# A change to a kernel

A Trainium2 kernel in Tile. Each change is traced through the code before it is run; then its result is given, and at the end why.

## The inputs

From the reference program:

~~~python
D_MODEL = 1024
BATCH = 1
SEQ = 128
DEPTH = 2
DEC_BATCH = 1
DEC_SEQ = 512
PAST_LEN = 128
GRID_W = 64
N_BRANCH = 4
BRANCH_W = 512
H_A = 8
N_A = 64
LORA_W = 64
LORA_A = 64
RWKV_GN_EPS = 64e-5
H_B = 8
NOPE = 64
ROPE = 32
VDIM = 64
Q_LORA = 256
KV_LORA = 128
ROPE_BASE = 10000.0
Q_BLOCK = 128
G_C = 4
CHUNK = 128
G_D = 4
NORM_EPS = 1e-6
IN_W = 5728
SHIFT_W = 1728
IN_SPLITS = (512, 1024, 1536, 1600, 1664, 1728, 2240, 2496, 2624, 2656, 3168, 3680, 4192, 4704, 5216)
kernel_name = 'hybrid_rwkv_mla_gmlp_fnet_diffusion_step'
~~~

The reference program's inputs, by name, type and shape:

~~~text
x_prompt: float32 [1, 128, 1024]
x_sample: float32 [1, 512, 1024]
state_rwkv_fwd: float32 [1, 2, 8, 64, 64]
state_rwkv_bwd: float32 [1, 2, 8, 64, 64]
cache_mla_ckv: float32 [1, 2, 128, 128]
cache_mla_krope: float32 [1, 2, 128, 32]
c: float32 [1, 1024]
c_ctx: float32 [1024]
norm_g: float32 [2, 1024]
w_ada: float32 [2, 1024, 3072]
b_ada: float32 [2, 3072]
w_in: float32 [2, 1024, 5728]
shift_mu: float32 [2, 1728]
rwkv_w0: float32 [2, 2, 512]
rwkv_w_up: float32 [2, 2, 64, 512]
rwkv_a0: float32 [2, 2, 512]
rwkv_a_up: float32 [2, 2, 64, 512]
rwkv_k_k: float32 [2, 512]
rwkv_k_a: float32 [2, 512]
rwkv_r_k: float32 [2, 8, 64]
rwkv_ln_g: float32 [2, 512]
rwkv_ln_b: float32 [2, 512]
mla_q_norm: float32 [2, 256]
mla_w_q_up: float32 [2, 256, 768]
mla_kv_norm: float32 [2, 128]
mla_w_kv_up: float32 [2, 128, 1024]
gmlp_ln_g: float32 [2, 512]
gmlp_ln_b: float32 [2, 512]
gmlp_w_s: float32 [2, 4, 128, 128]
gmlp_b_s: float32 [2, 4, 128]
w_branch: float32 [2, 4, 512, 1024]
w_merge: float32 [2, 1024, 4096]
b_merge: float32 [2, 4096]
w_out: float32 [2, 1024, 1024]
final_norm_g: float32 [1024]
~~~

## The kernel

This version passes the check below. Parts that the changes do not touch are left out, as marked.

~~~python
import math
from contextlib import ExitStack, contextmanager
import concourse.bass as bass
import concourse.tile as tile
from concourse import mybir
from concourse._compat import with_exitstack
F32 = mybir.dt.float32
F32R = mybir.dt.float32r
F16 = mybir.dt.float16
AF = mybir.ActivationFunctionType
ALU = mybir.AluOpType
PSUM = bass.MemoryType.PSUM
DRAM = bass.MemoryType.DRAM
AX = mybir.AxisListType
D = 1024
T = 640
TC = 128
TL = 512
# ... lines 19 to 24 stand in the diff
_o = 0
for _n, _c in (("ng", 8), ("bada", 48), ("mu", 14), ("kk", 4), ("ka", 4), ("rk", 4), ("lng", 4), ("lnb", 4),
               ("qn", 2), ("kvn", 1), ("bm", 32), ("wa0", 16)):
# ... lines 28 to 31 left out
C_BLK = 128
# ... lines 33 to 36 left out
C_SEL = C_I64 + 64
NC_ = C_SEL + 2
@with_exitstack
def trunk(ctx: ExitStack, tc: tile.TileContext, A: dict, O: dict, dbg: dict):
    nc = tc.nc
    mm = nc.tensor.matmul
    V, S_, G = nc.vector, nc.scalar, nc.gpsimd
    cst = ctx.enter_context(tc.tile_pool(name="cst", bufs=1))
    lay = ctx.enter_context(tc.tile_pool(name="lay", bufs=2))
    wp = ctx.enter_context(tc.tile_pool(name="wp", bufs=3))
    hp_ = ctx.enter_context(tc.tile_pool(name="hp", bufs=1))
    ev = ctx.enter_context(tc.tile_pool(name="ev", bufs=1))
    dr = ctx.enter_context(tc.tile_pool(name="dr", bufs=1, space=DRAM))
# ... lines 50 to 63 stand in the diff
        while True:
            try:
                next(g)
            except StopIteration as e:
                return e.value
    def mix(main, side, rate):
        owed = 0.0
        for _ in main:
            owed += rate
            while owed >= 1.0:
                next(side, None)
                owed -= 1.0
# ... lines 76 to 78 left out
    blk = con[:, C_BLK:C_BLK + 128]
# ... lines 80 to 82 left out
    i64 = con[:, C_I64:C_I64 + 64]
    sel = con[0:4, C_SEL:C_SEL + 2]
    ones = cst.tile([128, 128], F32, name="ones")
# ... lines 86 to 95 left out
    cond = cst.tile([128, 8, 2], F32, name="cond")
    nc.sync.dma_start(cond, A["cond"])
    cth = cst.tile([128, 8, 2], F32, name="cth")
# ... lines 99 to 104 stand in the diff
    def wload(src, n, leng=None):
        raw = wp.tile([128, 512], F32, tag="wr", name="wr", bufs=3)
        nc.sync.dma_start(raw[:, :n], src)
        hi = wp.tile([128, 512], F32R, tag="wh", name="wh", bufs=3)
        lo = wp.tile([128, 512], F32R, tag="wl", name="wl", bufs=3)
        split(hi[:, :n], lo[:, :n], raw[:, :n], leng)
        return hi, lo
    def dense(src, K, act, step=1):
        ps = dense_ps()
        ahi, alo = act
        for k0 in range(0, K, 4):
            hi, lo = wload(src[:, k0 * 128:(k0 + 4) * 128], 512)
            for k in range(k0, k0 + 4):
                c = slice((k - k0) * 128, (k - k0) * 128 + 128)
                for wt, at, stp in ((hi, ahi, 0), (hi, alo, 1), (lo, ahi, 2)):
                    for b in range(2):
                        mm(ps[:, b, :320], wt[:, c], at(k)[:, b * 320:b * 320 + 320],
                           start=(k == 0 and stp == 0), stop=(k == K - 1 and stp == 2))
                if (k + 1) % step == 0 and k + 1 < K:
                    yield
        return ps[:, :, :320]
    def v2(t):
        return t.rearrange("p (b n) -> p b n", b=2)
    def rsqrt(out, x, n=T):
        t = tmp(n)
        S_.activation(out, x, AF.Abs_reciprocal_sqrt)
# ... lines 131 to 144 stand in the diff
    def layer_params(l):
        vec = lay.tile([128, NV], F32, tag="vec", name="vec")
        nc.sync.dma_start(vec, A["vec"][l])
        def g(n):
# ... lines 149 to 187 stand in the diff
        h_hi = hp_.tile([128, 8, T], F32R, tag="hhi", name="hhi")
        h_lo = hp_.tile([128, 8, T], F32R, tag="hlo", name="hlo")
# ... lines 190 to 199 stand in the diff
            xr = tmp()
            V.tensor_mul(xr, xt[:, k, :], rstd)
            hf = tmp(tag="f")
            for sg, (t0, n, _) in enumerate(SEGS):
                S_.activation(h_hi[:, k, t0:t0 + n], xr[:, t0:t0 + n], AF.Identity,
                              bias=mod[:, k, sg:sg + 1], scale=s1[:, k, sg:sg + 1])
# ... lines 206 to 210 left out
        def win(c, step=1):
            return dense(A["w_in"][l, c], 8, H, step)
        def shifted(c, ps, out):
            z = tmp()
            S_.copy(v2(z), ps)
            s = tmp()
# ... lines 217 to 223 stand in the diff
            S_.activation(v2(th), ps, AF.Tanh, scale=0.5)
            V.scalar_tensor_tensor(v2(th), v2(th), 1.0, ps, op0=ALU.add, op1=ALU.mult)
            return th
        def to_spill(row, src):
            nc.sync.dma_start(spill[l][:, :, row, :].rearrange("c p t -> p c t"),
                              src.rearrange("p (c t) -> p c t", t=64))
        def put_o(n, kc, t):
            nc.sync.dma_start(odr[l][n, kc], t)
        def zget(i):
# ... lines 233 to 268 stand in the diff
                for c in range(4):
                    ps = yield from win(c0 + c)
                    if c0 in (25, 29):
                        z = tmp(tag="f")
                        S_.activation(v2(z), ps, AF.Gelu_apprx_tanh)
                    elif c0 == 37:
                        z = tmp(tag="f")
                        S_.copy(v2(z), ps)
                    else:
# ... lines 278 to 291 stand in the diff
                kr = xa[:, 6:8, :].rearrange("p a t -> p (a t)")[:, 0:768]
                nc.sync.dma_start(kr[64:96, T:768], A["ckrope"][l])
                S_.copy(kr[64:96, 0:TC], z[64:96, 0:TC])
# ... lines 295 to 304 left out
                def normed(cs, gain, n):
                    raw = xa[:, 4:6, :]
                    sq = tmp()
                    for i, c in enumerate(cs):
                        ps = yield from win(c)
                        S_.copy(v2(raw[:, i, :]), ps)
                        s2 = sq if i == 0 else tmp()
                        S_.activation(s2, raw[:, i, :], AF.Square)
# ... lines 313 to 321 stand in the diff
                        V.scalar_tensor_tensor(raw[:, i, :], raw[:, i, :], gain[:, i:i + 1], rs, op0=ALU.mult, op1=ALU.mult)
                    return raw
                ck = yield from normed((14,), p["kvn"], 128)
# ... lines 325 to 331 left out
                q = yield from normed((15, 16), p["qn"], 256)
                q_hi = ap_.tile([128, 2, T], F32R, name="qhi")
                q_lo = ap_.tile([128, 2, T], F32R, name="qlo")
# ... lines 335 to 342 stand in the diff
                        c_h, c_l = ck_hi[:, 128 * tt:128 * tt + 128], ck_lo[:, 128 * tt:128 * tt + 128]
                        mm(ps, c_h, wv_hi[:, 0:256], start=True, stop=False)
                        mm(ps, c_h, wv_lo[:, 0:256], start=False, stop=False)
                        mm(ps, c_l, wv_hi[:, 0:256], start=False, stop=True)
                        S_.copy(v_hi[:, tt, :], ps)
                        V.tensor_sub(v_lo[:, tt, :], ps, v_hi[:, tt, :].bitcast(F32))
                    return v_hi, v_lo
# ... lines 350 to 356 stand in the diff
                    for j in range(2):
                        src = ps[64 * j:64 * j + 64, :, :384]
                        dh = kt_hi[j][0:64, :].rearrange("p (b n) -> p b n", b=2)
                        S_.copy(dh, src)
# ... lines 361 to 367 stand in the diff
                            for i in range(2):
                                mm(ps[:, i, :320], a, b[:, k, i * 320:i * 320 + 320],
                                   start=(k == 0 and stp == 0), stop=(k == 1 and stp == 2))
# ... lines 371 to 378 left out
                    qh_hi = a2.tile([96, T], F32R, tag="qh", name="qhh")
                    qh_lo = a2.tile([96, T], F32R, tag="ql", name="qhl")
                    split(qh_hi, qh_lo, qf)
# ... lines 382 to 388 stand in the diff
                        for i in range(kn // hn):
                            mm(ps[:, i, :hn], a, kk_[:, k0 + i * hn:k0 + i * hn + hn], start=(stp == 0), stop=(stp == 2))
                    sv = ps[:, 0:kn // hn, :hn]
# ... lines 392 to 394 left out
                    pe = a2.tile([128, T], F32, tag="pe", name="pe", bufs=8) if b else a2.tile([128, TC], F32, tag="pc", name="pc")
                    S_.activation(pe[:, 0:kn].rearrange("p (b n) -> p b n", n=hn), sv, AF.Exp, bias=st[:, 1:2], scale=scale,
                                  accum_out=st[:, 2:3])
# ... lines 398 to 404 stand in the diff
                        src = pn[0][:, 0:128] if kt == 0 else pn[1 + b][:, 128 * (kt - 1):128 * kt]
                        nc.tensor.transpose(tp[:, 128 * b:128 * b + 128], src, ident)
                    ph = a2.tile([128, 512], F32R, tag="ph", name="ph")
                    pl = a2.tile([128, 512], F32R, tag="pl", name="pl")
                    w = 128 * n
                    S_.copy(ph[:, 0:w], tp[:, 0:w])
# ... lines 411 to 422 stand in the diff
                    if hd < 8:
# ... lines 424 to 444 stand in the diff
                    ps = yield from win(21 + c)
                    sg = silu2(ps)
# ... lines 447 to 453 stand in the diff
                def t1k(name, shape=(128, 4, 64), dt=F32):
                    return rw.tile(list(shape), dt, tag="t1", name=name, bufs=14)
                def t2k(name, shape):
                    return rw.tile([128] + list(shape), F32, tag="t2", name=name, bufs=8)
                def t05(name):
                    return rw.tile([128, 4, 64], F16, tag="th", name=name, bufs=6)
                def keep(name, shape, dt=F32):
                    return rw.tile([128] + list(shape), dt, tag="k" + name, name=name, bufs=3)
                def b3(ps):
                    return ps[:, 0:256].rearrange("p (a t) -> p a t", t=64)
                def bc(ap, n):
                    return ap[:, None, :].to_broadcast([128, n, ap.shape[-1]])
                def intra(seg, i, d):
                    t0, n, nch = SEGS[seg]
                    c0 = t0 // 64
                    ch = c0 + (i if d == 0 else nch - 1 - i)
                    first = i < nch // 2
                    rk = rw.tile([128, 16, 64], F32, tag="rk", name="rk", bufs=3)
                    nc.sync.dma_start(rk, spill[l][ch])
# ... lines 473 to 491 stand in the diff
                    V.tensor_scalar(lw, thw.rearrange("p a t -> p (a t)"), -0.5 * DECAY, -0.5 * DECAY, op0=ALU.mult, op1=ALU.add)
                    Lc = t1k("Lc", (128, 256))
                    V.tensor_tensor_scan(Lc, smask, lw, 0.0, op0=ALU.mult, op1=ALU.add)
# ... lines 495 to 501 left out
                    PC = keep("PC", (4,))
                    G.tensor_copy(PC, P[:, :, 64])
                    Pi, Pe = P[:, :, 1:65], P[:, :, 0:64]
# ... lines 505 to 517 stand in the diff
                    V.tensor_mul(Ks[:, :, 1, :], kt, IP)
                    V.scalar_tensor_tensor(IP, tha, 1.0, IP, op0=ALU.add, op1=ALU.mult)
                    V.tensor_mul(Ks[:, :, 0, :], IP, inp(3))
# ... lines 521 to 528 left out
                    for hp in range(4):
                        mm(ps[64:128, 128 * hp:128 * hp + 128], vb[:, hp, :], ident, start=True, stop=True)
                    ZZ = keep("ZZ", (4, 2, 64))
                    S_.copy(ZZ[64:128].rearrange("p a b c -> p (a b c)"), ps[64:128, :])
# ... lines 533 to 548 stand in the diff
                        S_.copy(AT[HALF[j]], GK[0:64, j])
                        S_.copy(AT16[HALF[j]], GK[0:64, j])
                    yield
# ... lines 552 to 554 left out
                    KT = keep("KT", (4, 2, 64))
                    S_.copy(KT.rearrange("p a b c -> p (a b c)"), ps)
                    yield
                    XZ = t1k("XZ", (128, 2, 4, 64), F16)
                    ps = bank1()
                    for u, j in units:
                        rr = HALF[j]
# ... lines 562 to 567 left out
                    for lev in range(1, 6):
# ... lines 569 to 576 left out
                        for u, j in units:
                            rr = HALF[j]
# ... lines 579 to 581 left out
                        XZ = t1k("XZ", (128, 2, 4, 64), F16) if lev < 5 else t2k("XZf", (2, 4, 64))
                        V.tensor_add(XZ.rearrange("p x a t -> p (x a t)"), old.rearrange("p x a t -> p (x a t)"), ps)
                        yield
                    Dm = t1k("Dm")
                    G.tensor_sub(Dm, bc(i64, 4), XZ[:, 0])
                    ps = bank1()
                    for u, j in units:
                        rr = HALF[j]
                        mm(ps[rr, 64 * u:64 * u + 64], AT[rr, u, :], XZ[rr, 0, u, :], start=True, stop=True)
                    V.tensor_add(Dm, Dm, b3(ps))
                    yield
# ... lines 593 to 602 stand in the diff
                    for u, j in units:
                        mm(ps[HALF[j], 64 * u:64 * u + 64], GK[hi_, j, u, :], ZZ[hi_, u, j, :], start=True, stop=True)
                    RV = keep("RV", (4, 64))
                    S_.copy(RV, b3(ps))
                    return Qs, ZZ, GR, Z1, RV, KT, PC, ch, first
                def chain(it, d, St):
                    Qs, ZZ, GR, Z1, RV, KT, PC, ch, first = it
                    ps = bank1()
                    for u, j in units:
                        rr = HALF[j]
# ... lines 613 to 678 left out
        def gmlp():
            with tc.tile_pool(name=f"cd{l}", bufs=1) as c1, tc.tile_pool(name=f"ce{l}", bufs=2) as c2:
                vg = c1.tile([128, 4, T], F32, name="vg")
                for c in range(4):
                    nc.sync.dma_start(vg[:, c, :], zdr[l][16 + c])
                gg = c1.tile([128, 2, 512], F32, name="gg")
                nc.sync.dma_start(gg, A["gmlp_ln"][l].partition_broadcast(128))
                bs = c1.tile([128, 4, 128], F32, name="bs")
                nc.sync.dma_start(bs, A["gmlp_bs"][l].partition_broadcast(128))
                ws = c1.tile([128, 4, 128], F32, name="ws")
                nc.sync.dma_start(ws, A["gmlp_ws"][l])
                mx = c1.tile([128, 4, T], F32, name="mx")
                st = c1.tile([128, 5, 2], F32, name="st")
                vt = c1.tile([128, 5, 512], F32, name="vt")
                for tt in range(5):
                    tp = bank1()
                    for c in range(4):
                        nc.tensor.transpose(tp[:, 128 * c:128 * c + 128], vg[:, c, 128 * tt:128 * tt + 128], ident)
                    bst = c2.tile([128, 6], F32, tag="bst", name="bst")
                    V.bn_stats(bst, tp)
                    V.bn_aggr(st[:, tt, :], bst)
                    S_.copy(vt[:, tt, :], tp)
                    yield
                rs = c1.tile([128, 5], F32, name="rs")
                x5 = c1.tile([128, 5], F32, name="x5")
                V.tensor_scalar_add(x5, st[:, :, 1], 1e-5)
                rsqrt(rs, x5, 5)
                yield
                for tt in range(5):
                    V.tensor_scalar(vt[:, tt, :], vt[:, tt, :], st[:, tt, 0:1], rs[:, tt:tt + 1], op0=ALU.subtract, op1=ALU.mult)
                    V.tensor_mul(vt[:, tt, :], vt[:, tt, :], gg[:, 0, :])
                    V.tensor_add(vt[:, tt, :], vt[:, tt, :], gg[:, 1, :])
                    yield
                    ps = bank1()
                    for c in range(4):
                        mm(ps[:, 128 * c:128 * c + 128], vt[:, tt, 128 * c:128 * c + 128], ws[:, c, :], start=True, stop=True)
                    V.tensor_add(mx[:, :, 128 * tt:128 * tt + 128], ps.rearrange("p (c t) -> p c t", c=4), bs)
                    yield
                for c in range(4):
                    u = zget(12 + c)
                    V.tensor_mul(u, u, mx[:, c, :])
                    sg = zget(4 + c)
                    V.scalar_tensor_tensor(sg, sg, 0.5, u, op0=ALU.mult, op1=ALU.mult)
                    put_o(2, c, sg)
                    yield
        def fourier():
            with tc.tile_pool(name=f"fd{l}", bufs=1) as c1, tc.tile_pool(name=f"fe{l}", bufs=2) as c2:
# ... lines 726 to 735 left out
                for g in range(4):
                    fz = zget(20 + g)
                    f_hi = c1.tile([128, T], F32R, tag="fh", name="fh")
                    f_lo = c1.tile([128, T], F32R, tag="fl", name="fl")
# ... lines 740 to 753 left out
                    def pos(tts, oe, ne, od, nd):
                        pse = (bank1(), bank1())
                        for half, (o, n) in enumerate(((oe, ne), (od, nd))):
                            for i, tt in enumerate(tts):
                                a, b = (x[:, tt, 128 * half:128 * half + 128] for x in (ab_hi, ab_lo))
                                fh, fl = (x[:, o + i * n:o + i * n + n] for x in (ft_hi, ft_lo))
# ... lines 760 to 766 left out
                    for t0, n, tts, oe, ne, od, nd in ((0, TC, (0,), oEc, 66, oDc, 64), (TC, TL, (1, 2, 3, 4), oE, 258, oD, 256)):
                        e, dd = pos(tts, oe, ne, od, nd)
# ... lines 769 to 771 left out
                        V.tensor_add(yv[:, t0 + m + 1:t0 + n][:, ::-1], e[:, 1:m], dd[:, 0:m - 1])
                        yield
                    sg = zget(8 + g)
# ... lines 775 to 805 stand in the diff
                    V.scalar_tensor_tensor(sg, sg, 0.5, yc, op0=ALU.mult, op1=ALU.mult)
                    put_o(0, c, sg)
                    yield
        def load_o(m1, n):
            hi, lo = [], []
# ... lines 811 to 814 left out
                a = m1.tile([128, T], F32R, tag="ob", name="ohi", bufs=12)
                b = m1.tile([128, T], F32R, tag="ob", name="olo", bufs=12)
# ... lines 817 to 820 left out
        def merge(m1, mg, n, first):
            o = load_o(m1, n)
            for m in range(8):
# ... lines 824 to 829 left out
                else:
                    V.scalar_tensor_tensor(v2(gt), v2(gt), 1.0, ps, op0=ALU.add, op1=ALU.mult)
                    G.tensor_add(mg[:, m, :], mg[:, m, :], gt)
# ... lines 833 to 863 stand in the diff
                run(merge(m1, mg, n, False))
# ... lines 865 to 876 stand in the diff
            acc = xpool.tile([128, T], F32, tag="acc", name="acc")
# ... lines 878 to 884 stand in the diff
                if l + 1 < L:
                    nc.sync.dma_start(xdr[m], xn[:, m, :])
# ... lines 887 to 890 left out
    def square_acc(acc, x, first):
        if first:
            S_.activation(acc, x, AF.Square)
        else:
            sq = tmp()
            S_.activation(sq, x, AF.Square)
            V.tensor_add(acc, acc, sq)
    psum_l = ctx.enter_context(ExitStack())
# ... lines 899 to 901 left out
    acc = xpool.tile([128, T], F32, tag="acc", name="acc0")
    for k in range(8):
        nc.scalar.dma_start(xt[:, k, :], A["x"][k])
    run(ada(0, 0, 4))
    for k in range(8):
# ... lines 907 to 916 stand in the diff
        o = tmp(tag="f")
        V.scalar_tensor_tensor(o, xt[:, k, :], fng[:, k:k + 1], rstd, op0=ALU.mult, op1=ALU.mult)
        nc.sync.dma_start(O["y"][k], o)
def _layout(i):
# ... lines 921 to 924 left out
    def ktile(w, m):
        K, M = w.shape
# ... lines 927 to 933 left out
    nm = ["r", "k", "v", "wdf", "wdb", "ad", "ga", "qd", "kvd", "kr", "gb", "u", "vc", "gc", "f", "gd"]
    c = {n: np.arange(sp[j], sp[j + 1]) for j, n in enumerate(nm)}
    swap = np.arange(32) ^ 1
    cols = np.concatenate([c["r"], c["k"], c["v"], c["wdf"], c["wdb"], c["ad"], c["kr"], c["kr"][swap], c["kvd"], c["qd"],
# ... lines 938 to 944 left out
    a["w_out"] = np.stack([ktile(i["w_out"][l], 128) for l in range(L)])
# ... lines 946 to 950 left out
    a["cckv"] = np.ascontiguousarray(i["cache_mla_ckv"][0].transpose(0, 2, 1))
    a["ckrope"] = np.ascontiguousarray(i["cache_mla_krope"][0].transpose(0, 2, 1))
# ... lines 953 to 960 stand in the diff
    vec = np.zeros((L, 128, NV), f)
    for l in range(L):
# ... lines 963 to 996 left out
    row = np.repeat(np.arange(TL // 64, dtype=f), 64)
# ... lines 998 to 1008 left out
    ch = np.arange(128)
# ... lines 1010 to 1024 left out
    A = {k: nc.dram_tensor(f"in_{k}", v.shape, mb.dt.from_np(v.dtype), kind="ExternalInput").ap() for k, v in arrays.items()}
# ... lines 1026 to 1035 left out
    return tuple(np.ascontiguousarray(o) for o in outs)
# ... lines 1037 to 1044 left out
~~~

## The check

Each version is built for the chip and then run in the instruction-level simulator with its race detector on. The run must end, and the outputs must be finite and agree with the reference within bounds. A version can fail by a data race, a semaphore race, a deadlock, NaN or inf, wrong values, a read of memory that it has not written, or a refusal by the build. The simulator fills memory that was never written with NaN and refuses most reads of bytes that still belong to an earlier tile. Tile gives a tile its slot at its first write; tiles of one tag take their slots in the order in which the code first writes them, while other ready work may be reordered; a deadlock over slots is found when the kernel is built.

## Change 1, to the kernel above

~~~diff
--- before.py
+++ after.py
@@ -19,6 +19,8 @@
 L = 2
 NORM_EPS = 1e-6
 GN_EPS = 64e-5
+RATE_A = 1.2
+RATE_R = 1.2
 DECAY = math.exp(-0.5)
 SEGS = ((0, TC, 2), (TC, TL, 8))
 VEC = {}
@@ -50,14 +52,18 @@
     xpool = ctx.enter_context(tc.tile_pool(name="xp", bufs=1))
     cur = {}
     @contextmanager
-    def banks(nd, nm):
-        with tc.tile_pool(name="pd", bufs=nd, space=PSUM) as a, tc.tile_pool(name="pm", bufs=nm, space=PSUM) as b:
-            cur["d"], cur["m"] = a, b
+    def banks(nd, nm, ns=0, no=0):
+        with ExitStack() as es:
+            for key, n in (("d", nd), ("m", nm), ("s", ns), ("o", no)):
+                if n:
+                    cur[key] = es.enter_context(tc.tile_pool(name="p" + key, bufs=n, space=PSUM))
             yield
     def bank1():
         return cur["m"].tile([128, 512], F32, tag="m1", name="m1")
     def dense_ps():
         return cur["d"].tile([128, 2, 512], F32, tag="d", name="dps")
+    def score_ps():
+        return cur["s"].tile([128, 2, 512], F32, tag="s", name="sps")
     def tmp(n=T, tag="t"):
         return ev.tile([128, T], F32, tag=tag, name=tag, bufs=5 if tag == "t" else 2)[:, :n]
     def run(g):
@@ -99,6 +105,9 @@
     S_.activation(cth, cond, AF.Tanh, scale=0.5)
     V.scalar_tensor_tensor(cth, cth, 1.0, cond, op0=ALU.add, op1=ALU.mult)
     V.tensor_scalar_mul(cth, cth, 0.5)
+    condS = cst.tile([128, 8, 4], F32R, name="condS")
+    V.tensor_copy(condS[:, :, 0:2], cth)
+    V.tensor_sub(condS[:, :, 2:4], cth, condS[:, :, 0:2].bitcast(F32))
     def split(hi, lo, src, leng=None):
         S_.copy(hi, src)
         (leng or G).tensor_sub(lo, src, hi.bitcast(F32))
@@ -131,14 +140,18 @@
         V.tensor_mul(t, out, out)
         V.scalar_tensor_tensor(t, t, -0.5, x, op0=ALU.mult, op1=ALU.mult)
         V.scalar_tensor_tensor(out, t, 1.5, out, op0=ALU.add, op1=ALU.mult)
-    def colsum(ps, lhs, rhs, first=True, last=True):
+    def colsum(lhs, rhs, use):
         for b in range(2):
-            mm(ps[:, b, :320], lhs, rhs[:, b * 320:b * 320 + 320], start=first, stop=last)
+            ps = bank1()[:, :320]
+            cols = slice(b * 320, b * 320 + 320)
+            mm(ps, lhs, rhs[:, cols], start=True, stop=True)
+            use(cols, ps)
     def tap(name, ap):
         if name in dbg:
             nc.sync.dma_start(dbg[name], ap)
     spill = [dr.tile([10, 128, 16, 64], F32, name=f"spill{l}") for l in range(L)]
     odr = [dr.tile([4, 4, 128, T], F32, name=f"odr{l}") for l in range(L)]
+    thdr = [dr.tile([10, 128, 16, 64], F32, name=f"thdr{l}") for l in range(L)]
     zdr = [dr.tile([24, 128, T], F32, name=f"zdr{l}") for l in range(L)]
     xdr = dr.tile([8, 128, T], F32, name="xdr")
     lp = {}
@@ -149,39 +162,35 @@
             o, c = VEC[n]
             return vec[:, o:o + c]
         p = {n: g(n) for n in VEC}
-        d = lay.tile([128, 14 + 14 + 4 + 8 + 32], F32, tag="der", name="der")
+        d = lay.tile([128, 14 + 14 + 4 + 4 + 32 + 16], F32, tag="der", name="der")
         V.tensor_scalar(d[:, 0:14], p["mu"], -1.0, 1.0, op0=ALU.mult, op1=ALU.add)
         V.tensor_scalar_mul(d[:, 14:28], p["mu"], 0.5)
         V.tensor_scalar_mul(d[:, 28:32], p["kk"], -0.5)
-        for dd in range(2):
-            V.tensor_scalar_mul(d[:, 32 + 4 * dd:36 + 4 * dd], p["ka"], 0.5)
-        V.tensor_scalar_mul(d[:, 40:72], p["bm"], 0.5)
-        p["omu"], p["hmu"], p["kkn"], p["kah"], p["bmh"] = d[:, 0:14], d[:, 14:28], d[:, 28:32], d[:, 32:40], d[:, 40:72]
+        V.tensor_scalar_mul(d[:, 32:36], p["ka"], 0.5)
+        V.tensor_scalar_mul(d[:, 36:68], p["bm"], 0.5)
+        V.tensor_scalar_mul(d[:, 68:84], p["wa0"], 0.5)
+        p["omu"], p["hmu"], p["kkn"], p["kah"], p["bmh"], p["wah"] = (
+            d[:, 0:14], d[:, 14:28], d[:, 28:32], d[:, 32:36], d[:, 36:68], d[:, 68:84])
         p["mod"] = lay.tile([128, 24, 2], F32, tag="mod", name="mod")
         lp[l] = p
     def ada(l, n0, n1):
         p = lp[l]
-        with tc.tile_pool(name=f"ada{l}_{n0}", bufs=1) as ap_:
-            condS = ap_.tile([128, 8, 128], F32R, name="condS")
-            G.memset(condS.bitcast(F32), 0.0)
-            V.tensor_copy(condS[:, :, 0:2], cth)
-            V.tensor_sub(condS[:, :, 2:4], cth, condS[:, :, 0:2].bitcast(F32))
-            tps = bank1()
-            for n in range(n0, n1):
-                ps = bank1()
-                for k in range(8):
-                    hi, lo = wload(A["w_ada"][l, n, k // 2, :, 512 * (k % 2):512 * (k % 2) + 512], 512, V if l == 0 else None)
-                    mm(ps, condS[:, k, :], hi, start=(k == 0), stop=False)
-                    mm(ps, condS[:, k, :], lo, start=False, stop=(k == 7))
-                    if k % 2:
-                        yield
-                row = tmp(512)[0:4, :]
-                S_.copy(row, ps[0:4, :])
-                for q in range(4):
-                    c = (n - n0) * 4 + q
-                    mm(tps[:, 2 * c:2 * c + 2], row[:, 128 * q:128 * q + 128], sel, start=True, stop=True)
-            a, b = n0 * 4, n1 * 4
-            V.tensor_add(p["mod"][:, a:b, :].rearrange("p m s -> p (m s)"), tps[:, 0:2 * (b - a)], p["bada"][:, 2 * a:2 * b])
+        tps = bank1()
+        for n in range(n0, n1):
+            ps = bank1()
+            for k in range(8):
+                hi, lo = wload(A["w_ada"][l, n, k // 2, :, 512 * (k % 2):512 * (k % 2) + 512], 512, V if l == 0 else None)
+                mm(ps[0:4, :], condS[:, k, :], hi, start=(k == 0), stop=False)
+                mm(ps[0:4, :], condS[:, k, :], lo, start=False, stop=(k == 7))
+                if k % 2:
+                    yield
+            row = tmp(512)[0:4, :]
+            S_.copy(row, ps[0:4, :])
+            for q in range(4):
+                c = (n - n0) * 4 + q
+                mm(tps[:, 2 * c:2 * c + 2], row[:, 128 * q:128 * q + 128], sel, start=True, stop=True)
+        a, b = n0 * 4, n1 * 4
+        V.tensor_add(p["mod"][:, a:b, :].rearrange("p m s -> p (m s)"), tps[:, 0:2 * (b - a)], p["bada"][:, 2 * a:2 * b])
     def layer(l, xt, acc):
         p = lp[l]
         mod = p["mod"]
@@ -190,10 +199,8 @@
         s1 = lay.tile([128, 8, 2], F32, tag="s1", name="s1")
         V.scalar_tensor_tensor(s1, mod[:, 8:16, :], 1.0, p["ng"][:, :, None].to_broadcast([128, 8, 2]),
                                op0=ALU.add, op1=ALU.mult)
-        ps = dense_ps()
-        colsum(ps, ones, acc)
         xm = tmp()
-        V.tensor_scalar(v2(xm), ps[:, :, :320], 1.0 / D, NORM_EPS, op0=ALU.mult, op1=ALU.add)
+        colsum(ones, acc, lambda c, ps: V.tensor_scalar(xm[:, c], ps, 1.0 / D, NORM_EPS, op0=ALU.mult, op1=ALU.add))
         rstd = tmp()
         rsqrt(rstd, xm)
         for k in range(8):
@@ -217,7 +224,7 @@
             V.tensor_add(s[:, 1:T - 1], z[:, 0:T - 2], z[:, 2:T])
             G.tensor_copy(s[:, 0:T:TC][:, 0:2], z[:, 1:T:TC][:, 0:2])
             G.tensor_copy(s[:, TC - 1:T:TL], z[:, TC - 2:T - 1:TL])
-            S_.mul(v2(z), ps, p["omu"][:, c:c + 1])
+            S_.mul(z, z, p["omu"][:, c:c + 1])
             V.scalar_tensor_tensor(out, s, p["hmu"][:, c:c + 1], z, op0=ALU.mult, op1=ALU.add)
         def silu2(ps, tag="t"):
             th = tmp(tag=tag)
@@ -233,36 +240,56 @@
             t = tmp()
             nc.sync.dma_start(t, zdr[l][i])
             return t
-        def proj_rkv():
-            with tc.tile_pool(name=f"kk{l}", bufs=2) as kp:
-                for c in range(4):
-                    ps = yield from win(4 + c)
-                    k = kp.tile([128, T], F32, tag="k", name="k")
-                    shifted(4 + c, ps, k)
-                    to_spill(4 + c, k)
-                    sq = tmp()
-                    S_.activation(sq, k, AF.Square, scale=p["kk"][:, c:c + 1])
-                    n2 = dense_ps()
-                    colsum(n2, blk, sq)
-                    V.tensor_scalar_max(v2(sq), n2[:, :, :320], 1e-24)
-                    rn = tmp()
-                    rsqrt(rn, sq)
-                    kh = kp.tile([128, T], F32, tag="kh", name="kh")
-                    V.scalar_tensor_tensor(kh, k, p["kkn"][:, c:c + 1], rn, op0=ALU.mult, op1=ALU.mult)
-                    to_spill(12 + c, kh)
-                    yield
-                for c in (0, 1, 2, 3, 8, 9, 10, 11):
-                    ps = yield from win(c)
-                    z = kp.tile([128, T], F32, tag="k", name="rv")
-                    shifted(c, ps, z)
-                    to_spill(c, z)
-                    yield
-                ps = yield from win(12)
-                z = kp.tile([128, T], F32, tag="k", name="wd")
-                shifted(12, ps, z)
-                S_.activation(TW[0:64, :], z[0:64, :], AF.Tanh)
+        def low_rank(kp, src, w):
+            for d in range(2):
+                x2 = kp.tile([128, T], F32R, tag="x2", name="x2")
+                t = tmp()[0:64, :]
+                fn = (AF.Tanh, AF.Copy)[w]
+                row = 64 if (d == 1 and w == 0) else 0
                 for t0, n, _ in SEGS:
-                    S_.activation(TW[64:128, t0:t0 + n][:, ::-1], z[64:128, t0:t0 + n], AF.Tanh)
+                    o = t[:, t0:t0 + n]
+                    S_.activation(o if d == 0 else o[:, ::-1], src[row:row + 64, t0:t0 + n], fn)
+                S_.copy(x2[0:64, :], t)
+                V.tensor_sub(x2[64:128, :], t, x2[0:64, :].bitcast(F32))
+                hi, lo = wload(A["lora_up"][l, d, w], 512)
+                yield
+                for hp in range(4):
+                    ps = dense_ps()
+                    c = slice(128 * hp, 128 * hp + 128)
+                    for b in range(2):
+                        mm(ps[:, b, :320], hi[:, c], x2[:, 320 * b:320 * b + 320], start=True, stop=False)
+                        mm(ps[:, b, :320], lo[0:64, c], x2[0:64, 320 * b:320 * b + 320], start=False, stop=True)
+                    row = 8 * d + 4 * w + hp
+                    th = tmp()
+                    S_.activation(v2(th), ps[:, :, :320], AF.Tanh, scale=0.5, bias=p["wah"][:, row:row + 1])
+                    nc.sync.dma_start(thdr[l][:, :, row, :].rearrange("c p t -> p c t"), th.rearrange("p (c t) -> p c t", t=64))
+                    yield
+        def proj_rkv(kp):
+            def unit(c, k, sq):
+                rn = tmp()
+                colsum(blk, sq, lambda q, ps: V.tensor_scalar_max(sq[:, q], ps, 1e-24))
+                rsqrt(rn, sq)
+                kh = kp.tile([128, T], F32, tag="kh", name="kh", bufs=1)
+                V.scalar_tensor_tensor(kh, k, p["kkn"][:, c:c + 1], rn, op0=ALU.mult, op1=ALU.mult)
+                to_spill(12 + c, kh)
+            ps = yield from win(12)
+            z = kp.tile([128, T], F32, tag="k", name="wd")
+            shifted(12, ps, z)
+            yield
+            yield from low_rank(kp, z, 0)
+            late = None
+            for c in (4, 5, 6, 7, 0, 1, 2, 3, 8, 9, 10, 11):
+                ps = yield from win(c)
+                z = kp.tile([128, T], F32, tag="k", name="rkv")
+                shifted(c, ps, z)
+                to_spill(c, z)
+                if late is not None:
+                    unit(*late)
+                    late = None
+                if 4 <= c < 8:
+                    sq = kp.tile([128, T], F32, tag="sq", name="sq")
+                    S_.activation(sq, z, AF.Square, scale=p["kk"][:, c - 4:c - 3])
+                    late = (c - 4, z, sq)
                 yield
         def fill():
             for base, c0 in ((16, 29), (20, 37), (12, 25), (4, 33), (8, 41), (0, 17)):
@@ -278,14 +305,12 @@
                         z = silu2(ps, "f")
                     nc.sync.dma_start(zdr[l][base + c], z)
                     yield
-        def attention():
+        def attention(kp, heads_begin):
             with tc.tile_pool(name=f"at{l}", bufs=1) as ap_, tc.tile_pool(name=f"a2{l}", bufs=2) as a2:
                 ps = yield from win(13)
-                z = tmp()
+                z = kp.tile([128, T], F32, tag="k", name="z13")
                 shifted(13, ps, z)
-                S_.copy(AD[0:64, :], z[0:64, :])
-                for t0, n, _ in SEGS:
-                    S_.copy(AD[64:128, t0:t0 + n][:, ::-1], z[0:64, t0:t0 + n])
+                yield from low_rank(kp, z, 1)
                 nc.sync.dma_start(O["krope"][l], z[64:96, 0:TC])
                 xa = xpool.tile([128, 8, T], F32, tag="x", name="xa")
                 att = xa[:, 0:4, :]
@@ -313,9 +338,7 @@
                         if i:
                             V.tensor_add(sq, sq, s2)
                         yield
-                    sps = dense_ps()
-                    colsum(sps, ones, sq)
-                    V.tensor_scalar(v2(sq), sps[:, :, :320], 1.0 / n, NORM_EPS, op0=ALU.mult, op1=ALU.add)
+                    colsum(ones, sq, lambda q, ps: V.tensor_scalar(sq[:, q], ps, 1.0 / n, NORM_EPS, op0=ALU.mult, op1=ALU.add))
                     rs = tmp()
                     rsqrt(rs, sq)
                     for i in range(len(cs)):
@@ -335,8 +358,8 @@
                 for i in range(2):
                     split(q_hi[:, i, :], q_lo[:, i, :], q[:, i, :], V)
                 def values(vhalf):
-                    v_hi = a2.tile([128, 6, 256], F32R, tag="vhi", name="vhi")
-                    v_lo = a2.tile([128, 6, 256], F32R, tag="vlo", name="vlo")
+                    v_hi = a2.tile([128, 6, 256], F32R, tag="vhi", name="vhi", bufs=1)
+                    v_lo = a2.tile([128, 6, 256], F32R, tag="vlo", name="vlo", bufs=1)
                     wv_hi, wv_lo = wload(A["w_v"][l, :, 256 * vhalf:256 * vhalf + 256], 256)
                     for tt in range(6):
                         ps = bank1()[:, 0:256]
@@ -350,7 +373,7 @@
                 scale = 96.0 ** -0.5
                 def keys(pr):
                     wk_hi, wk_lo = wload(A["w_k"][l, pr], 128)
-                    ps = dense_ps()
+                    ps = score_ps()
                     for a, b, stp in ((wk_hi, ck_hi, 0), (wk_hi, ck_lo, 1), (wk_lo, ck_hi, 2)):
                         for i in range(2):
                             mm(ps[:, i, :384], a[:, 0:128], b[:, i * 384:i * 384 + 384], start=(stp == 0), stop=(stp == 2))
@@ -361,7 +384,7 @@
                         V.tensor_sub(kt_lo[j][0:64, :].rearrange("p (b n) -> p b n", b=2), src, dh.bitcast(F32))
                 def queries(hd):
                     wq_hi, wq_lo = wload(A["w_q"][l, hd], 256)
-                    ps = dense_ps()
+                    ps = score_ps()
                     for k in range(2):
                         w1, w2 = wq_hi[:, 128 * k:128 * k + 128], wq_lo[:, 128 * k:128 * k + 128]
                         for a, b, stp in ((w1, q_hi, 0), (w1, q_lo, 1), (w2, q_hi, 2)):
@@ -382,7 +405,7 @@
                     return qh_hi, qh_lo
                 def scores(j, qh, b):
                     k0, kn = (0, TC) if b == 0 else (TC, T)
-                    ps = dense_ps()
+                    ps = score_ps()
                     hn = kn if b == 0 else 320
                     qa, qb = (t[:, 128 * b:128 * b + 128] for t in qh)
                     for a, kk_, stp in ((qa, kt_hi[j], 0), (qa, kt_lo[j], 1), (qb, kt_hi[j], 2)):
@@ -398,7 +421,7 @@
                     V.reciprocal(st[:, 3:4], st[:, 2:3])
                     (V if b % 2 else G).tensor_scalar_mul(pe[:, 0:kn], pe[:, 0:kn], st[:, 3:4])
                     return pe
-                def weighted(pn, vv, pr, j, o, kt):
+                def weighted(pn, vv, pr, j, kt, o):
                     n = 1 if kt == 0 else 4
                     tp = bank1()
                     for b in range(n):
@@ -411,12 +434,19 @@
                     V.tensor_sub(pl[:, 0:w], tp[:, 0:w], ph[:, 0:w].bitcast(F32))
                     vc0 = 128 * (pr % 2)
                     vh, vl = (t[:, kt, vc0:vc0 + 128] for t in vv)
-                    out = o[:, 0, 0:TC] if kt == 0 else o[:, 1, :]
+                    if kt == 0:
+                        oc = bank1()
+                    out = oc[:, 0:TC] if kt == 0 else o
                     first, last = kt < 2, kt in (0, 5)
                     mm(out, vh, ph[:, 0:w], start=first, stop=False)
                     mm(out, vl, ph[:, 0:w], start=False, stop=False)
                     mm(out, vh, pl[:, 0:w], start=False, stop=last)
+                    if last:
+                        r = slice(64 * j, 64 * j + 64)
+                        S_.copy(att[r, pr, 0:TC] if kt == 0 else att[r, pr, TC:T], out[r, :])
                 prev = None
+                yield
+                heads_begin()
                 vals = None
                 for hd in range(9):
                     pr, j = hd // 2, hd % 2
@@ -424,21 +454,19 @@
                         if j == 0:
                             keys(pr)
                         qh = queries(hd)
-                        if hd % 4 == 0:
-                            vals = values(hd // 4)
+                        if hd == 0:
+                            vals = values(0)
                     pn = []
                     if prev is not None:
-                        o = dense_ps()
+                        o = cur["o"].tile([128, 512], F32, tag="o", name="ops")
                     for b in range(6):
                         if hd < 8 and b < 5:
                             pn.append(scores(j, qh, b))
                         if prev is not None:
-                            weighted(prev[0], prev[1], prev[2], prev[3], o, b)
+                            weighted(*prev, b, o)
                         yield
-                    if prev is not None:
-                        r = slice(64 * prev[3], 64 * prev[3] + 64)
-                        S_.copy(att[r, prev[2], 0:TC], o[r, 0, 0:TC])
-                        S_.copy(att[r, prev[2], TC:T], o[r, 1, :])
+                    if hd == 4:
+                        vals = values(1)
                     prev = (pn, vals, pr, j)
                 tap(f"att{l}", att)
                 for c in range(4):
@@ -447,7 +475,7 @@
                     V.scalar_tensor_tensor(sg, sg, 0.5, att[:, c, :], op0=ALU.mult, op1=ALU.mult)
                     put_o(1, c, sg)
                     yield
-        def recurrence(y, ksum):
+        def recurrence(y):
             with tc.tile_pool(name=f"rw{l}", bufs=1) as rw:
                 units = [(u, j) for u in range(4) for j in range(2)]
                 HALF = (slice(0, 64), slice(64, 128))
@@ -473,19 +501,8 @@
                     def inp(kind):
                         a = rk[:, 4 * kind:4 * kind + 4, :]
                         return a if d == 0 else a[:, :, ::-1]
-                    ps = bank1()
-                    tcol = slice(t0 + 64 * i, t0 + 64 * i + 64)
-                    rr = HALF[d]
-                    for w in range(2):
-                        src = (TW, AD)[w]
-                        for hp in range(4):
-                            o = 256 * w + 64 * hp
-                            mm(ps[:, o:o + 64], lup[rr, w, 128 * hp:128 * hp + 128], src[rr, tcol], start=True, stop=True)
-                    yield
                     th = t2k("th", (8, 64))
-                    V.tensor_add(th, ps.rearrange("p (a t) -> p a t", t=64),
-                                 p["wa0"][:, 8 * d:8 * d + 8, None].to_broadcast([128, 8, 64]))
-                    S_.activation(th, th, AF.Tanh, scale=0.5)
+                    nc.sync.dma_start(th, thdr[l][c0 + i][:, 8 * d:8 * d + 8, :])
                     yield
                     thw, tha = th[:, 0:4, :], th[:, 4:8, :]
                     lw = t1k("lw", (128, 256))
@@ -505,13 +522,6 @@
                     kt = t1k("kt")
                     V.scalar_tensor_tensor(kt, tha, -1.0, p["kah"][:, 0:4, None].to_broadcast([128, 4, 64]), op0=ALU.add, op1=ALU.mult)
                     V.scalar_tensor_tensor(kt, kt, 1.0, inp(1), op0=ALU.add, op1=ALU.mult)
-                    dst = ksum[:, :, 64 * ch:64 * ch + 64]
-                    if d == 1:
-                        dst = dst[:, :, ::-1]
-                    if first:
-                        G.tensor_copy(dst, kt)
-                    else:
-                        G.tensor_add(dst, dst, kt)
                     yield
                     Ks = t2k("Ks", (4, 2, 64))
                     Qs = keep("Qs", (4, 2, 64))
@@ -533,16 +543,16 @@
                     yield
                     GK = t2k("GK", (2, 4, 64))
                     GR = keep("GR", (2, 4, 64))
-                    for j in range(2):
+                    gps = (bank1(), bank1())
+                    for u, j in units:
                         rr = HALF[j]
-                        ps = bank1()
-                        for u in range(4):
-                            mm(ps[:, 128 * u:128 * u + 128], Ks[rr, u].rearrange("p a t -> p (a t)"),
-                               Qs[rr, u].rearrange("p a t -> p (a t)"), start=True, stop=True)
-                        p8 = ps.rearrange("p (a t) -> p a t", t=128)
-                        for x, gx in enumerate((GK, GR)):
+                        mm(gps[j][:, 128 * u:128 * u + 128], Ks[rr, u].rearrange("p a t -> p (a t)"),
+                           Qs[rr, u].rearrange("p a t -> p (a t)"), start=True, stop=True)
+                    for x, gx in enumerate((GK, GR)):
+                        for j in range(2):
+                            p8 = gps[j].rearrange("p (a t) -> p a t", t=128)
                             V.tensor_mul(gx[:, j], p8[:, :, 64 * x:64 * x + 64], bc(maskG[:, 64 * x:64 * x + 64], 4))
-                        yield
+                    yield
                     AT = t1k("AT")
                     AT16 = t05("AT16")
                     for j in range(2):
@@ -593,10 +603,9 @@
                     ps = bank1()
                     for u, j in units:
                         rr = HALF[j]
-                        mm(ps[rr, 64 * u:64 * u + 64], XZ[rr, 0, u, :], i64[rr, :], start=True, stop=False)
-                        mm(ps[rr, 64 * u:64 * u + 64], Dm[rr, u, :], XZ[rr, 1, u, :], start=False, stop=True)
+                        mm(ps[rr, 64 * u:64 * u + 64], Dm[rr, u, :], XZ[rr, 1, u, :], start=True, stop=True)
                     Z1 = keep("Z1", (4, 64))
-                    S_.copy(Z1, b3(ps))
+                    V.tensor_add(Z1, XZ[:, 1], b3(ps))
                     yield
                     ps = bank1()
                     hi_ = HALF[1]
@@ -775,31 +784,31 @@
                     V.scalar_tensor_tensor(sg, sg, 0.5, yv, op0=ALU.mult, op1=ALU.mult)
                     put_o(3, g, sg)
                     yield
-        def rec_out(y, ksum):
+        def rec_out(y):
             with tc.tile_pool(name=f"gn{l}", bufs=2) as gp:
                 for c in range(4):
-                    ps = dense_ps()
-                    colsum(ps, blk, y[:, c, :])
+                    rv = gp.tile([128, 5, T], F32, tag="rv", name="rv")
+                    for i, (src, row) in enumerate(((spill, c), (spill, 8 + c), (spill, 4 + c), (thdr, 4 + c), (thdr, 12 + c))):
+                        nc.sync.dma_start(rv[:, i, :].rearrange("p (c t) -> p c t", t=64), src[l][:, :, row, :].rearrange("c p t -> p c t"))
                     yc = tmp()
-                    V.scalar_tensor_tensor(v2(yc), ps[:, :, :320], -1.0 / 64, v2(y[:, c, :]), op0=ALU.mult, op1=ALU.add)
+                    colsum(blk, y[:, c, :],
+                           lambda q, ps: V.scalar_tensor_tensor(yc[:, q], ps, -1.0 / 64, y[:, c, q], op0=ALU.mult, op1=ALU.add))
                     sq = tmp()
                     S_.activation(sq, yc, AF.Square)
                     yield
-                    ps = dense_ps()
-                    colsum(ps, blk, sq)
-                    V.tensor_scalar(v2(sq), ps[:, :, :320], 1.0 / 64, GN_EPS, op0=ALU.mult, op1=ALU.add)
+                    colsum(blk, sq, lambda q, ps: V.tensor_scalar(sq[:, q], ps, 1.0 / 64, GN_EPS, op0=ALU.mult, op1=ALU.add))
                     rs = tmp()
                     rsqrt(rs, sq)
                     yield
                     V.tensor_mul(yc, yc, rs)
                     V.tensor_scalar(yc, yc, p["lng"][:, c:c + 1], p["lnb"][:, c:c + 1], op0=ALU.mult, op1=ALU.add)
-                    rv = gp.tile([128, 2, T], F32, tag="rv", name="rv")
-                    for i, row in enumerate((c, 8 + c)):
-                        nc.sync.dma_start(rv[:, i, :].rearrange("p (c t) -> p c t", t=64), spill[l][:, :, row, :].rearrange("c p t -> p c t"))
-                    V.scalar_tensor_tensor(rv[:, 0, :], rv[:, 0, :], p["rk"][:, c:c + 1], ksum[:, c, :], op0=ALU.mult, op1=ALU.mult)
-                    ps = dense_ps()
-                    colsum(ps, blk, rv[:, 0, :])
-                    V.tensor_mul(v2(rv[:, 1, :]), v2(rv[:, 1, :]), ps[:, :, :320])
+                    ks = rv[:, 3, :]
+                    for t0, n, _ in SEGS:
+                        V.tensor_add(ks[:, t0:t0 + n], ks[:, t0:t0 + n], rv[:, 4, t0:t0 + n][:, ::-1])
+                    V.tensor_scalar(ks, ks, -2.0, p["kah"][:, c:c + 1], op0=ALU.add, op1=ALU.mult)
+                    V.scalar_tensor_tensor(ks, ks, 2.0, rv[:, 2, :], op0=ALU.add, op1=ALU.mult)
+                    V.scalar_tensor_tensor(ks, rv[:, 0, :], p["rk"][:, c:c + 1], ks, op0=ALU.mult, op1=ALU.mult)
+                    colsum(blk, ks, lambda q, ps: V.tensor_mul(rv[:, 1, q], rv[:, 1, q], ps))
                     V.tensor_add(yc, yc, rv[:, 1, :])
                     yield
                     sg = zget(c)
@@ -833,31 +842,31 @@
                 yield
         def seq(*gs):
             for g in gs:
-                yield from g
-        with tc.tile_pool(name=f"rwk{l}", bufs=1) as rw_keep:
-            lup = rw_keep.tile([128, 2, 512], F32, name="lup")
-            nc.sync.dma_start(lup, A["lora_up"][l])
-            TW = rw_keep.tile([128, T], F32, name="TW")
-            AD = rw_keep.tile([128, T], F32, name="AD")
-            run(proj_rkv())
-            if l == 0:
-                run(ada(0, 4, 6))
+                for _ in g:
+                    yield
+        def attention_psum():
             psum_l.close()
-            psum_l.enter_context(banks(3, 2))
-            fl = fill()
-            mix(attention(), fl, 0.8)
+            psum_l.enter_context(banks(1, 3, 1, 1))
+        fl = fill()
+        with tc.tile_pool(name=f"kk{l}", bufs=2) as kp:
+            rkv = proj_rkv(kp)
             psum_l.close()
-            psum_l.enter_context(banks(2, 4))
-            yk = xpool.tile([128, 8, T], F32, tag="x", name="yk")
-            y, ksum = yk[:, 0:4, :], yk[:, 4:8, :]
-            mix(recurrence(y, ksum), fl, 1.0)
-            run(fl)
-            tap(f"y{l}", y)
+            psum_l.enter_context(banks(2, 2, 1))
+            gate = ada(0, 4, 6) if l == 0 else iter(())
+            mix(attention(kp, attention_psum), seq(rkv, gate, fl), RATE_A)
+            for _ in seq(rkv, gate):
+                pass
+        psum_l.close()
+        psum_l.enter_context(banks(2, 4))
+        y = xpool.tile([128, 8, T], F32, tag="x", name="yk")[:, 0:4, :]
+        mix(recurrence(y), fl, RATE_R)
+        run(fl)
+        tap(f"y{l}", y)
         if l + 1 < L:
             layer_params(l + 1)
         with tc.tile_pool(name=f"mg{l}", bufs=1) as m1:
             mg = m1.tile([128, 8, T], F32, name="mg")
-            side = seq(gmlp(), fourier(), rec_out(y, ksum))
+            side = seq(gmlp(), fourier(), rec_out(y))
             mix(merge(m1, mg, 1, True), side, 1.0)
             run(side)
             for n in (2, 3, 0):
@@ -865,12 +874,10 @@
             tap(f"mg{l}", mg)
             gh = lay.tile([128, 8, 2], F32, tag="gh", name="gh")
             V.tensor_scalar_mul(gh, mod[:, 16:24, :], 0.5)
-            mh = [m1.tile([128, T], F32R, tag="ob", name=f"mh{i}", bufs=12) if i < 6 else None for i in range(8)]
-            mh = [t if t is not None else m1.tile([128, T], F32R, tag="mx", name=f"mh{i}", bufs=4) for i, t in enumerate(mh)]
-            ml = [m1.tile([128, T], F32R, tag="ob", name=f"ml{i}", bufs=12) if i < 6 else None for i in range(8)]
-            ml = [t if t is not None else m1.tile([128, T], F32R, tag="mx", name=f"ml{i}", bufs=4) for i, t in enumerate(ml)]
+            mh = hp_.tile([128, 8, T], F32R, tag="hhi", name="mh")
+            ml = hp_.tile([128, 8, T], F32R, tag="hlo", name="ml")
             for k in range(8):
-                split(mh[k], ml[k], mg[:, k, :], V)
+                split(mh[:, k, :], ml[:, k, :], mg[:, k, :], V)
             if l + 1 < L:
                 run(ada(l + 1, 0, 4))
             xn = xpool.tile([128, 8, T], F32, tag="x", name="xn")
@@ -878,7 +885,7 @@
             for m in range(8):
                 xo = tmp()
                 nc.sync.dma_start(xo, A["x"][m] if l == 0 else xdr[m])
-                ps = run(dense(A["w_out"][l, m], 8, (lambda k: mh[k], lambda k: ml[k])))
+                ps = run(dense(A["w_out"][l, m], 8, (lambda k: mh[:, k, :], lambda k: ml[:, k, :])))
                 for sg, b, o, a, n in ((0, 0, 0, 0, TC), (1, 0, TC, TC, 192), (1, 1, 0, 320, 320)):
                     V.scalar_tensor_tensor(xn[:, m, a:a + n], ps[:, b, o:o + n], gh[:, m, sg:sg + 1], xo[:, a:a + n],
                                            op0=ALU.mult, op1=ALU.add)
@@ -907,10 +914,8 @@
         square_acc(acc, xt[:, k, :], k == 0)
     for l in range(L):
         xt, acc = layer(l, xt, acc)
-    ps = dense_ps()
-    colsum(ps, ones, acc)
     xm = tmp()
-    V.tensor_scalar(v2(xm), ps[:, :, :320], 1.0 / D, NORM_EPS, op0=ALU.mult, op1=ALU.add)
+    colsum(ones, acc, lambda c, ps: V.tensor_scalar(xm[:, c], ps, 1.0 / D, NORM_EPS, op0=ALU.mult, op1=ALU.add))
     rstd = tmp()
     rsqrt(rstd, xm)
     for k in range(8):
@@ -953,8 +958,8 @@
     st = np.stack([i["state_rwkv_fwd"][0], i["state_rwkv_bwd"][0]], 1)
     st = st.transpose(0, 1, 2, 4, 3).reshape(L, 2, 4, 128, 64)
     a["state"] = np.ascontiguousarray(st.transpose(0, 3, 1, 2, 4).reshape(L, 128, 8, 64))
-    a["lora_up"] = np.ascontiguousarray(
-        np.stack([i["rwkv_w_up"], i["rwkv_a_up"]], 3).reshape(L, 128, 2, 512))
+    up = np.stack([i["rwkv_w_up"], i["rwkv_a_up"]], 2)
+    a["lora_up"] = np.concatenate([up, up], 3)
     a["gmlp_ln"] = np.stack([i["gmlp_ln_g"], i["gmlp_ln_b"]], 1)
     a["gmlp_bs"] = np.ascontiguousarray(i["gmlp_b_s"])
     a["gmlp_ws"] = np.ascontiguousarray(i["gmlp_w_s"].transpose(0, 3, 1, 2))
~~~

### Trace

1. The hunks, in order.
- Rate constants; `banks` gains PSUM pools "s" and "o"; `score_ps`.
- `condS` becomes a global `[128, 8, 4]` F32R tile. `ada` writes `ps[0:4, :]` and loses the memset.
- `colsum` uses two `bank1()` tiles and a callback; `thdr` DRAM tiles; `der` grows to 84 columns with `wah`.
- `shifted` scales `z` in place.
- New `low_rank` (tag `x2`, `thdr`); `proj_rkv` defers `unit` by one trip (tags `k`, `sq`, `kh`).
- `attention`: `z13` in tag `k`; `vhi`/`vlo` at one slot; `score_ps`; `weighted` evacuates itself; `heads_begin()`; `values(1)` moved.
- `recurrence`: `th` from `thdr`; `ksum` gone; `gps` pair; `Z1` by an add.
- `rec_out` rebuilds `ks`.
- Schedule: `attention` mixed with `seq(rkv, gate, fl)`; `mh`/`ml` in tags `hhi`/`hlo`; `lora_up` relaid.

2. PSUM totals. `banks(2, 2, 1)` is 4+2+2 = 8 banks, `banks(1, 3, 1, 1)` is 2+3+2+1 = 8, `banks(2, 4)` is 8. The Trainium skill, "PSUM — Partial Sum Buffer", gives 8 banks per partition, so all fit exactly.

3. Does tag `k` (pool `bufs=2`) survive the interleave? `dense` with K=8, step=1 yields 7 times. Main steps 1-7 are `win(13)`; step 8 writes `z13` and reaches the first yield of `low_rank(kp, z, 1)`. Side steps after main step n number about 1.2n: 8 after step 7, so `wd` was written first, at side step 8. Both slots are now live.
- Side `low_rank`: steps 9-13 (d=0), 14-18 (d=1); `wd` is last read at step 14.
- Side steps 19-25 are `win(4)`; step 26 makes the third `k` tile and takes the slot of `wd`.
- The fourth comes at side step 34, after main step 29 (34.8).
- `z13` is read at main steps 8 and 13, and at step 18 by the `O["krope"]` DMA and `S_.copy(kr[64:96, 0:TC], z[64:96, 0:TC])`. Lines 295 to 304 are left out; the old `z` was a rotating `tmp()`.
The printed reads precede step 29, which closes the question.

4. The deferred `unit`. At c=5 the live `k` tiles are c=4 and c=5. `unit(0, k, sq)` runs after `shifted(5, ...)` and before c=6 allocates. The last one, for c=7, runs on the c=0 trip. `sq` has two slots and one pending tile. `p["kk"][:, c - 4:c - 3]` covers 0..3, and `to_spill(12 + c, kh)` rows 12..15 as before. Two slots suffice.

5. Tag `x2` (2 slots). Allocations come at main 8, side 9, main 13, side 14. Main's first is last read at main step 12, ahead of main 13. Side's first is last read at side step 13 (after main 11), and side 14 follows main 12, so the true order is main 8, side 9, side 14, main 13. Side 14 reuses side 9's slot, whose last matmul is side step 13, issued before it. Main 13 reuses main 8's slot, last read at main step 12. No cycle forms.

6. Tags `wh`/`wl` (3 slots). A pair is held across yields by both generators. Main's `low_rank` pair lives over steps 8-12; the side loads at 9 and, after main 12, at 14. The pair of step 13 lives to 17; the side loads at 19, after main 16. In `dense` a pair lives 4 steps, about 5 steps of the other generator, with at most two loads there when the other is in `dense` or `low_rank` too. The third slot absorbs this. In `keys` and `queries` a load is consumed without a printed yield.

7. Pool "d" with two slots: each generator holds one `dense_ps()` and consumes it right after return, before any yield. One slot each.

8. Does `heads_begin()` close the PSUM pools while the side holds an open accumulator? Main steps: 7, then 10 for `low_rank` (17), `normed((14,))` 7+1 (25), `normed((15, 16))` 16 (41), then the `yield` before `heads_begin()` (42). Yields in left-out lines 295-304 and 325-331 are not known. After main 42 the side has run floor(50.4) = 50 steps; the float sum near 50.4 is not at a boundary. Side trips end at 26, 34, 42, 50. Step 50 is the end of the c=7 trip: `shifted` has consumed `ps`, and `late` holds only SBUF tiles. On the printed count the switch falls on a clean boundary. This alignment is fragile, and holds on the printed count only.

9. After the switch "d" has one slot, used by the side alone until the closing `win(21 + c)`. If the side is mid-`win` then, main's `dense_ps()` would need the held slot. On the printed yields, heads take 9×6 = 54 steps, main 43-96, so the side stands at floor(115.2) = 115. `proj_rkv` ends at 18+96 = 114.
- l=0: step 115 is the first `ada(0, 4, 6)` step. It holds `tps` and `ps` in "m" (3 slots) and no dense slot. It has 8 yields, side 115-122; step 123 finishes it and enters `fill`'s first `win`. Main's `win(21)` runs steps 97-103, consumed in step 104; the side count after 103 is floor(123.6) = 123.
- So side step 123 opens `dense_ps()` while main's accumulator is unconsumed.

10. Is that a cycle? After step 103 main has issued k=0..6; k=7 is issued in step 104. Side step 123 issues its k=0 matmuls into a new tag "d" tile before that. Main's tile is released by `silu2(ps)` in step 104, which needs main's k=7 matmuls; these use main's second weight pair, already loaded, so they are ready work that may be reordered ahead. Main then opens `win(22)` in step 105, corrected: step 104 ends at the loop's `yield`. Its tile queues behind the side's tile in first-write order, which is released only at side step 130.

11. Side step 124 follows main 104, 125 follows 105, 126-127 follow 106. Weight loads in code order: W1 side first pair (123), W2 main first pair (105), W3 side second pair (k0=4, side step 127), which still finds the third slot. The side completes and releases "d". W4, main's second pair (109), reuses W1. The side's next `win` starts at 131 (after main 110), W5 reuses W3, consumed before the side releases "d". Main's group needs W2 and W4 only. Main's next first pair (113) is W6, and the side's second (135, after 113) is W7, reusing W4. Each owner gets both pairs, provided the offset holds. For l=1 the side opens "d" at 115, main loads at 97 and 101, the side's second pair at 119 follows main 100: order side, main, side, main. Also served.

12. Values. `tanh(0.5·ps + 0.5·wa0)` matches; rows `8 * d + 4 * w + hp` match the old `wa0` layout. The duplicated `up` rows give hi·hi + hi·lo, plus `lo[0:64]`·hi. `ks` = ((ta_f+ta_b−2)·kah+2)·k equals the two `kt`. The old `Z1` was XZ0 transposed plus Dm term; the new one uses `XZ[:, 1]`, an fp16-level transpose refined by the same term; lines 562-581 are left out. `values(1)` follows head 3's `weighted`, so one slot holds.

13. Operands. `V.tensor_sub(x2[64:128, :], t, x2[0:64, :]...)` has both inputs at partition 0. `gps[0]` and `gps[1]` give each row tile its bank. On F32R matmuls with 4 stationary columns the Trainium skill does not say. The SBUF total cannot be formed.

14. No printed line gives a certain fault. The riskiest points are the pool switch, closed on the printed count only by the step-50 boundary after `yield` / `heads_begin()`, and the single "d" slot, closed by `wh`/`wl` `bufs=3`. A build refusal or slot deadlock remains possible. The version is expected to pass.

Verdict before the run: it passes the check (chance of passing: 57 in 100).

### Result

The version passed the check.

## Why change 1 passed

A near version produced NaN or inf:

~~~text
NonfiniteError: zdr0_103 has 81920 nan elements, 100%
~~~

From that version to this one:

~~~diff
--- before.py
+++ after.py
@@ -843,5 +843,6 @@
         def seq(*gs):
             for g in gs:
-                yield from g
+                for _ in g:
+                    yield
         def attention_psum():
             psum_l.close()
@@ -852,6 +853,8 @@
             psum_l.close()
             psum_l.enter_context(banks(2, 2, 1))
-            mix(attention(kp, attention_psum), seq(rkv, ada(0, 4, 6) if l == 0 else (), fl), RATE_A)
-            run(rkv)
+            gate = ada(0, 4, 6) if l == 0 else iter(())
+            mix(attention(kp, attention_psum), seq(rkv, gate, fl), RATE_A)
+            for _ in seq(rkv, gate):
+                pass
         psum_l.close()
         psum_l.enter_context(banks(2, 4))
~~~

The most fragile place is the generator `fl = fill()`, which is driven from three places: inside `seq(rkv, gate, fl)` beside attention, then `mix(recurrence(y), fl, RATE_R)`, then `run(fl)`. The rule comes from the code and Python's generator semantics: a generator suspended in `yield from g` closes `g` when it is itself discarded.

`fill` has 24 chunks of 8 steps, 192 in all. On the printed yields attention has 42 + 54 + 32 = 128 steps, so the side gets 153. In layer 0, `rkv` takes 114 and `gate` 8, which leaves 31 for `fl`: three chunks of base 16. The unfinished `seq` is then dropped.

With `yield from g` that closes `fl`. The later `next(side, None)` and `run(fl)` return at once, and on that count rows 0 to 15 and 19 to 23 of `zdr[0]` are never stored. The message reports 81920 NaN elements, 100%, in `zdr0`: 128 × 640, one whole row. It does not name the row or the reader; likely a `zget` or a load in `gmlp`.

With `for _ in g:` / `yield`, dropping `seq` leaves `fl` suspended, and it resumes. The earlier passing kernel was safe because it passed `fl` directly to `mix`, and its `seq` was finished by `run(side)`.

On a chip. No chip run of this version is shown, and a pass in the simulator leaves that open.

The trace in hindsight. The trace forecast the pass without examining the place that broke in the near version: step 1 lists the schedule, but no step checks `seq` or the survival of `fl`. Steps 8 to 11 (pool switch, single "d" slot) carried the verdict; the pass settles the slot deadlock, SBUF space and 4-column F32R doubts for build and simulator.

Step 5 first lists main 13 before side 14 and corrects that order within the step. Steps 3, 8, 9 and 12 rested on left-out lines.

To carry over. When a change hands one generator to a wrapper that may be abandoned part-way and resumes it later, check whether the wrapper delegates with `yield from`, and count that every DRAM row the generator stores is still written before its first read.
